# A change to a kernel

A Trainium2 kernel in raw Bass. Each change is traced through the code before it is run; then its result is given, and at the end why.

## The inputs

From the reference program:

~~~python
D_MODEL = 1024
BATCH = 1
SEQ = 256
DEPTH = 1
SSM_EXPAND = 1
D_INNER = SSM_EXPAND * D_MODEL
SSM_HEAD_DIM = 64
SSM_HEADS = D_INNER // SSM_HEAD_DIM
SSM_GROUPS = 4
D_STATE = 128
CONV_K = 4
CONV_DIM = D_INNER + 2 * SSM_GROUPS * D_STATE
SSD_CHUNK = 128
DT_MIN = 1e-3
DT_MAX = 1e-1
NSA_HEAD_DIM = 64
NSA_HEADS = D_MODEL // NSA_HEAD_DIM
NSA_GROUPS = 4
NSA_REP = NSA_HEADS // NSA_GROUPS
NSA_WIDTH = NSA_HEADS * NSA_HEAD_DIM
NSA_KV_WIDTH = NSA_GROUPS * NSA_HEAD_DIM
CMP_BLOCK = 32
CMP_STRIDE = 16
CMP_HIDDEN = 2 * NSA_HEAD_DIM
SEL_BLOCK = 64
SEL_TOPN = 8
WINDOW = 256
Q_BLOCK = 64
N_EXPERTS = 32
TOP_K = 4
D_EXPERT = D_MODEL
SWIGLU_ALPHA = 1.702
SWIGLU_LIMIT = 7.0
NORM_EPS = 1e-5
IN_WIDTHS = (
    D_INNER,
    CONV_DIM,
    SSM_HEADS,
    NSA_WIDTH,
    NSA_KV_WIDTH, NSA_KV_WIDTH,
    NSA_KV_WIDTH, NSA_KV_WIDTH,
    NSA_KV_WIDTH, NSA_KV_WIDTH,
    3 * NSA_HEADS,
    2 * D_MODEL,
)
IN_DIM = int(sum(IN_WIDTHS))
~~~

The reference program's inputs, by name, type and shape:

~~~text
x: float32 [1, 256, 1024]
mix_norm_w: float32 [1, 1024]
w_in: float32 [1, 1024, 7744]
conv_w: float32 [1, 4, 2048]
conv_b: float32 [1, 2048]
dt_bias: float32 [1, 16]
a_log: float32 [1, 16]
d_skip: float32 [1, 16]
ssm_norm_w: float32 [1, 1024]
cmp_pos_k: float32 [1, 32, 64]
cmp_w1_k: float32 [1, 2048, 128]
cmp_w2_k: float32 [1, 128, 64]
cmp_pos_v: float32 [1, 32, 64]
cmp_w1_v: float32 [1, 2048, 128]
cmp_w2_v: float32 [1, 128, 64]
w_branch_ssm: float32 [1, 1024, 1024]
w_branch_nsa: float32 [1, 1024, 1024]
w_out: float32 [1, 1024, 1024]
ffn_norm_w: float32 [1, 1024]
router_w: float32 [1, 1024, 32]
router_b: float32 [1, 32]
w_gate_up: float32 [1, 32, 1024, 2048]
b_gate_up: float32 [1, 32, 2048]
w_down: float32 [1, 32, 1024, 1024]
b_down: float32 [1, 32, 1024]
final_norm_w: float32 [1024]
~~~

## The kernel

This version passes the check below. Parts that the changes do not touch are left out, as marked.

~~~python
from contextlib import ExitStack
import concourse.bass as bass
from concourse import mybir
F32 = mybir.dt.float32
I32 = mybir.dt.int32
U32 = mybir.dt.uint32
ALU = mybir.AluOpType
ACT = mybir.ActivationFunctionType
AX = mybir.AxisListType
P = 128
D = 1024
SEQ = 256
T = SEQ // P
KT = D // P
HEADS = 16
GROUPS = 4
REP = HEADS // GROUPS
DH = 64
CMP_BLOCK, CMP_STRIDE = 32, 16
NCMP = (SEQ - CMP_BLOCK) // CMP_STRIDE + 1
EXPERTS = 32
TOPK = 4
EPS = 1e-5
NEG = -1e30
CAP = 64
RING = 12
SLOT = 2048
OFF_Z, OFF_XBC, OFF_DT, OFF_Q = 0, 1024, 3072, 3088
OFF_KC, OFF_VC, OFF_KS, OFF_VS, OFF_KW, OFF_VW = 4112, 4368, 4624, 4880, 5136, 5392
OFF_NG, OFF_MG = 5648, 5696
UNITS = ([("xbc", m) for m in range(8)] + [("small", 0), ("kc", 0), ("vc", 0), ("ks", 0), ("w1k", 0),
         ("w1v", 0), ("kw", 0), ("vs", 0), ("vw", 0)] + [("q", m) for m in range(4)]
         + [("z", m) for m in range(4)] + [("mg", m) for m in range(8)]
         + [("bs", m) for m in range(4)] + [("bn", m) for m in range(4)] + [("wo", m) for m in range(4)])
NU = len(UNITS)
def token_order():
    u = {x: n for n, x in enumerate(UNITS)}
    out = []
    def unit(kind, m=0):
        out.extend([("H", u[(kind, m)]), ("P", u[(kind, m)])])
    for m in range(8):
# ... lines 42 to 75 left out
    halves = []
    for x in [("mg", m) for m in range(2, 8)] + [("bs", m) for m in range(4)]:
        halves += [("H", u[x]), ("P", u[x])]
    out += [halves.pop(0), ("GN", 3)]
    for k in range(17):
        if k + 2 < 16:
            out.append(("SC", k + 2))
# ... lines 83 to 97 left out
    out.append(("MT", 3))
    for m in range(4):
        unit("wo", m)
    return out
TOKENS = token_order()
def hybrid_block(nc, x, mix_norm_w, w_in, conv_w, conv_b, dt_bias, a_log, d_skip, ssm_norm_w,
                 cmp_pos_k, cmp_w1_k, cmp_w2_k, cmp_pos_v, cmp_w1_v, cmp_w2_v,
                 w_branch_ssm, w_branch_nsa, w_out, ffn_norm_w, router_w, router_b,
                 w_gate_up, b_gate_up, w_down, b_down, final_norm_w, out):
    with ExitStack() as ctx:
        def sb(name, shape, dt=F32):
            return ctx.enter_context(nc.sbuf_tensor(name, shape, dt))
        def sem(name):
            return ctx.enter_context(nc.semaphore(name))
        def part(t, off, *dims):
            n = 1
            for d in dims:
                n *= d
            names = "abcde"[:len(dims)]
            rank = len(t.shape) - 1
            flat = t[:] if rank == 1 else t[:].rearrange(
                "p " + " ".join("wxyz"[:rank]) + " -> p (" + " ".join("wxyz"[:rank]) + ")")
            v = flat[:, off:off + n]
            if len(dims) == 1:
                return v
            return v.rearrange("p (" + " ".join(names) + ") -> p " + " ".join(names),
                               **{c: d for c, d in zip(names[1:], dims[1:])})
        ring = sb("ring", [P, RING, SLOT])
        X = sb("X", [P, T, D])
        HT = sb("HT", [P, KT, SEQ])
        XC = sb("XC", [P, 16, SEQ])
        YV = sb("YV", [P, 8, SEQ])
        ZS = sb("ZS", [P, 8, SEQ])
        XDT = sb("XDT", [P, 3 * D])
        ST = sb("ST", [P, D])
        E = sb("E", [P, 2, 512])
        GM = sb("GM", [P, 2, P])
        EC = sb("EC", [P, 2, 512])
        CTE = sb("CTE", [P, 2, 512])
        TH = sb("TH", [P, 2, 512])
        QT = sb("QT", [P, 8, SEQ])
        KD = sb("KD", [P, 2, GROUPS, SEQ])
        VT = sb("VT", [P, 2, T, 256])
        PR = sb("PR", [P, P])
        PC = sb("PC", [P, P])
        PH = sb("PH", [P, 96])
        IDN = sb("IDN", [P, P])
        UPP = sb("UPP", [P, P])
        UST = sb("UST", [P, P])
        ONE = sb("ONE", [P, P])
        CM = sb("CM", [P, 256])
        CMC = sb("CMC", [P, T, 16])
        IOI = sb("IOI", [P, P], I32)
        IOT = sb("IOT", [P, P])
        EIO = sb("EIO", [P, EXPERTS])
        TH3 = sb("TH3", [P, 3])
        HM = sb("HM", [P, 8])
        W2K = sb("W2K", [P, 2, DH])
        W2V = sb("W2V", [P, DH])
        DTB = sb("DTB", [P, HEADS])
        ALG = sb("ALG", [P, HEADS])
        DCOL = sb("DCOL", [P, 8])
        RB = sb("RB", [P, EXPERTS])
        SM = sb("SM", [P, T, 64])
        DT = sb("DT", [P, 8, T, HEADS])
        ADT = sb("ADT", [P, T, HEADS])
        CS = sb("CS", [P, T, HEADS])
        DE = sb("DE", [P, HEADS])
        NG = sb("NG", [P, T, 48])
        ss = sb("ss", [P, 8])
        HID = sb("HID", [P, 2, GROUPS, 16])
        BDK = sb("BDK", [P, GROUPS, 2, 16])
        AMX = sb("AMX", [P, 3, 4, 4])
        VBD = part(ST, 0, 2, 8, DH)
        PCS = part(E, 0, T, HEADS, 16)
        PCT = part(E, 512, T, 2, P)
        CSR = part(EC, 512, 512)
        BTK = part(ZS, 0, GROUPS, P)
        HIDT = part(ST, 0, 5, P)
        KCP = EC[:].rearrange("p h (m j) -> p h m j", j=8)
        VCP = CTE[:].rearrange("p h (m j) -> p h m j", j=8)
        CST = part(GM, 0, 6, T, HEADS)
        RW_ = part(GM, 0, KT, EXPERTS)
        HVR = part(CTE, 0, 2, 2, REP, 16)
        KC2 = part(ZS, 0, GROUPS, SEQ)
        VC2 = part(ZS, 1024, GROUPS, SEQ)
        HN = part(ZS, 0, T, D)
        OT = part(ZS, 0, 8, SEQ)
        GA = part(XC, 0, T, 2048)
        SQ = EC
        SP = [part(XDT, 0, 2, 2, 256), part(XDT, 1024, 2, 2, 256), part(TH, 0, 2, 2, 256)]
        PTS = part(XDT, 2048, 2, 512)
        MG = GA[:, :, 0:D]
        H2 = part(XC, 0, T, D)
        H2T = part(XC, 2048, KT, SEQ)
        WFF = part(YV, 0, D)
        WFN = part(YV, 1024, D)
        BGU = part(KD, 0, 2048)
        BDN = part(VT, 0, D)
        XTS = part(ZS, 0, KT, 2, CAP)
        SGA = part(ZS, 1024, 512)
        GBU = part(ZS, 1536, 512)
        LBU = part(HT, 0, 512)
        ABU = part(HT, 512, 512)
        ATS = part(HT, 1024, 4, P)
        YSB = part(HT, 1536, 512)
        CTS = part(QT, 0, 2, T, P)
        SPR = part(QT, 512, T, 2, CAP)
        CPR = part(QT, 768, T, 2, P)
        OHE = part(QT, 1280, 2, CAP)
        C2 = part(QT, 1408, 2, T, 2)
        SLT = part(QT, 1424, T, EXPERTS)
        CW = part(QT, 1488, T, EXPERTS)
        MSK = part(QT, 1552, T, EXPERTS)
        LG = part(QT, 1616, T, EXPERTS)
        MX8 = part(QT, 1680, T, 8)
        CWT = part(QT, 1712, T, P)
        OH4 = part(XDT, 0, T, TOPK, EXPERTS)
        OW4 = part(XDT, 256, T, TOPK, EXPERTS)
        RT = part(XDT, 512, 16, T, 8)
        RJ = part(XDT, 1024, T, D)
        IX8 = sb("IX8", [P, T, 8], U32)
        RCI = sb("RCI", [P, 1], I32)
        psum = ctx.enter_context(nc.psum_tensor("psum", [P, 8, 512], F32))
        ring_full = [sem(f"ring_full{i}") for i in range(RING)]
        unit_done = sem("unit_done")
        proj_free = [sem(f"proj_free{i}") for i in range(3)]
        (x_in, rows_in, small_in, late_in, const_done, dve_own, act_own, pool_own, hn_ready, ht_full,
         ht_act, ht_dve, par_full, par_ready, hv_done, th_ready, th_used, xd_done, sm_ready, dt_e, dt_w,
         dt_l, adt_ready, s1_full, cs_ready, de_ready, xt_full, xdt_ready, bt_ready, xde_ready, a_full,
# ... lines 228 to 248 left out
        loads = {u: 2 if UNITS[u][0] == "small" else 1 for u in range(NU)}
        full_at, slot_total = {}, [0] * RING
        for u in range(NU):
            slot_total[u % RING] += 16 * loads[u]
            full_at[u] = slot_total[u % RING]
        bank_of, freed, uses = {}, {}, [0] * 3
        n = 0
        for u, (kind, _) in enumerate(UNITS):
# ... lines 257 to 259 left out
            uses[n % 3] += 1
            n += 1
        def slot_view(u, *dims):
            return part(ring, (u % RING) * SLOT, *dims)
        def bank(b, *dims, off=0):
            n = 1
            for d in dims:
                n *= d
            v = psum[:, b, off:off + n]
            if len(dims) == 1:
                return v
            names = "abcde"[:len(dims)]
            return v.rearrange("p (" + " ".join(names) + ") -> p " + " ".join(names),
                               **{c: d for c, d in zip(names[1:], dims[1:])})
        at_unit = {x: n for n, x in enumerate(UNITS)}
        def taken(eng, kind, m=0):
            u = at_unit[(kind, m)]
            eng.wait_ge(proj_free[bank_of[u]], freed[u] + 1)
        class Own:
            def __init__(self, eng, s):
                self.eng, self.s, self.n = eng, s, 0
            def mark(self, ins):
                self.n += 1
                ins.then_inc(self.s, 1)
            def settle(self):
                self.eng.wait_ge(self.s, self.n)
        EX2 = EXPERTS // 2
        def rounds(eng):
            eng.wait_ge(round_ready, 1)
            r = eng.value_load(RCI[0:1, 0:1], min_val=1, max_val=4)
            return r
        block = ctx.enter_context(nc.Block())
        @block.sync
        def _(sp):
            sp.dma_start(X[:], x[0].rearrange("(t p) d -> p t d", p=P)).then_inc(x_in, 16)
            def w_cols(w, c0, n):
                return w[0, :, c0:c0 + n].rearrange("(k p) n -> p k n", p=P)
            first = {"z": OFF_Z, "xbc": OFF_XBC, "q": OFF_Q, "kc": OFF_KC, "vc": OFF_VC, "ks": OFF_KS,
                     "vs": OFF_VS, "kw": OFF_KW, "vw": OFF_VW, "mg": OFF_MG}
            for u, (kind, m) in enumerate(UNITS):
                if u >= RING:
                    sp.wait_ge(unit_done, u - RING + 1)
                full = ring_full[u % RING]
                if kind == "small":
                    v = slot_view(u, KT, 64)
                    sp.dma_start(v[:, :, 0:16], w_cols(w_in, OFF_DT, 16)).then_inc(full, 16)
                    sp.dma_start(v[:, :, 16:64], w_cols(w_in, OFF_NG, 48)).then_inc(full, 16)
                elif kind in ("w1k", "w1v"):
                    w1 = cmp_w1_k if kind == "w1k" else cmp_w1_v
                    sp.dma_start(slot_view(u, 16, P), w1[0].rearrange("(k p) n -> p k n", p=P)).then_inc(full, 16)
                else:
                    w = {"bs": w_branch_ssm, "bn": w_branch_nsa, "wo": w_out}.get(kind, w_in)
                    sp.dma_start(slot_view(u, KT, 256), w_cols(w, first.get(kind, 0) + 256 * m, 256)
                                 ).then_inc(full, 16)
            def expert(e, n):
                for j in range(RING):
                    sp.wait_ge(unit_done, n * RING + (NU + j - RING + 1))
                    s = (NU + j) % RING
                    if j < 8:
                        src = w_gate_up[0, e, P * j:P * j + P, :].rearrange("(k p) n -> p k n", p=P)
                        dst = part(ring, s * SLOT, 1, 2048)
                    else:
                        src = w_down[0, e, 256 * (j - 8):256 * (j - 8) + 256, :].rearrange("(k p) n -> p k n", p=P)
                        dst = part(ring, s * SLOT, 2, 1024)
                    sp.dma_start(dst, src).then_inc(ring_full[s], 16)
            expert(0, 0)
            r = rounds(sp)
            with sp.Fori(1, r * EXPERTS) as n:
                expert(n % EXPERTS, n)
            sp.wait_ge(norm_ready, 1)
            sp.dma_start(out[0].rearrange("(t p) d -> p t d", p=P), RJ).then_inc(stored, 16)
            sp.wait_ge(stored, 16)
        @block.gpsimd
        def _(pool):
            own = Own(pool, pool_own)
            g = nc.gpsimd
# ... lines 336 to 420 left out
        def _(pe):
            mm = nc.tensor.matmul
            def tr(o, i):
                return nc.tensor.transpose(o, i, IDN[:, :])
            pe.wait_ge(const_done, 1)
            pe.wait_ge(rows_in, 16 * 6)
            tr(bank(4, P), PR[:]).then_inc(par_full, 1)
            for b in range(4):
                for kk in range(2):
                    for t in range(T):
                        if b == 0 and kk == 0:
                            pe.wait_ge(hn_ready, t + 1)
                        ins = tr(bank(b, 2, T, P)[:, kk, t], HN[:, t, P * (2 * b + kk):P * (2 * b + kk + 1)])
                ins.then_inc(ht_full, 1)
            pe.wait_ge(const_done, 2)
            def half_unit(u, half):
                kind, m = UNITS[u]
                b = bank_of[u]
                if half == 0:
                    if kind == "xbc" and m == 0:
                        pe.wait_ge(ht_act, 2)
                        pe.wait_ge(ht_dve, 2)
                    if freed[u]:
                        pe.wait_ge(proj_free[b], freed[u])
                    if kind == "bs" and m == 0:
                        pe.wait_ge(yn_ready, 4)
                    if kind == "bn" and m == 0:
                        pe.wait_ge(pv_read, 16)
                    if kind == "wo" and m == 0:
                        pe.wait_ge(mt_ready, 4)
                    pe.wait_ge(ring_full[u % RING], full_at[u])
                src = {"bs": YV[:], "bn": OT}.get(kind, HT[:])
                feature_major = kind in ("xbc", "kc", "vc", "ks", "kw", "q", "z")
                nco = 64 if kind == "small" else 256
                w = slot_view(u, KT, nco)
                rows = slice(P * half, P * half + P)
                for k in range(KT):
                    if feature_major:
                        ins = mm(bank(b, 2, SEQ)[:, half], w[:, k, rows], src[:, k, :],
                                 start=(k == 0), stop=(k == KT - 1))
                    else:
                        ins = mm(bank(b, 2, nco)[:, half], src[:, k, rows], w[:, k, :],
                                 start=(k == 0), stop=(k == KT - 1))
                if half == 1:
                    ins.then_inc(unit_done, 1)
            for kind, k in TOKENS:
                if kind == "H":
# ... lines 468 to 490 left out
                elif kind == "HID":
                    pe.wait_ge(kcp_ready, 4)
                    for kv in ("w1k", "w1v"):
                        pe.wait_ge(ring_full[at_unit[(kv, 0)] % RING], full_at[at_unit[(kv, 0)]])
                    for j in range(16):
                        for kv, src in ((0, KCP), (1, VCP)):
                            w1 = slot_view(at_unit[("w1v" if kv else "w1k", 0)], 16, P)
                            ins = mm(psum[64 * kv:64 * kv + 64, 7, 0:P], src[:, j // 8, :, j % 8], w1[:, j],
                                     start=(j == 0), stop=(j == 15))
                            if j == 15:
                                ins.then_inc(unit_done, 1)
                elif kind == "HT":
                    pe.wait_ge(hid_act, 1)
# ... lines 504 to 629 left out
                elif kind == "PV":
# ... lines 631 to 637 left out
                    else:
                        pe.wait_ge(pv_read, k)
                    pe.wait_ge(pt_act, k + 1)
                    pe.wait_ge(pt_dve, k + 1)
# ... lines 642 to 652 left out
                elif kind == "MT":
                    pe.wait_ge(mg_ready, k + 1)
                    if k >= 2:
                        pe.wait_ge(mt_ready, k - 1)
                    for kk in range(2):
                        for t in range(T):
                            ins = tr(bank(3 + k % 2, 2, T, P)[:, kk, t],
# ... lines 660 to 670 left out
            for t in range(T):
                for k in range(KT):
                    ins = mm(bank(7, EXPERTS, off=EXPERTS * t), H2T[:, k, P * t:P * t + P], RW_[:, k, :],
                             start=(k == 0), stop=(k == KT - 1))
            ins.then_inc(rt_full, 1)
            pe.wait_ge(msk_ready, 1)
            mm(bank(3, EXPERTS), UST[:], MSK[:, 0], start=True, stop=True)
            mm(bank(3, EXPERTS, off=32), ONE[:], MSK[:, 0], start=True, stop=False)
            mm(bank(3, EXPERTS, off=32), UST[:], MSK[:, 1], start=False, stop=True)
            mm(bank(3, EXPERTS, off=64), ONE[:], MSK[:, 0], start=True, stop=False)
            mm(bank(3, EXPERTS, off=64), ONE[:], MSK[:, 1], start=False, stop=True).then_inc(rk_full, 1)
            for t in range(T):
                ins = tr(bank(4, T, P)[0:EXPERTS, t], CW[:, t])
            ins.then_inc(cwt_full, 1)
            def gather():
                for k in range(KT):
                    for t in range(T):
                        ins = mm(bank(5 + k // 4, P, off=P * (k % 4)), H2[:, t, P * k:P * k + P],
                                 SPR[:, t].rearrange("p a b -> p (a b)"), start=(t == 0), stop=(t == T - 1))
                ins.then_inc(xte_full, 1)
            def combine(n, s):
                pe.wait_ge(o_read, n * 2 + 1)
                for t in range(T):
                    for h in range(2):
                        r = slice(64 * h, 64 * h + 64)
                        ins = mm(psum[:, 3 + 2 * t + h, :], CTS[r, 1 - s, t], YSB[r, :], start=True, stop=True)
                    ins.then_inc(o_full, 1)
# ... lines 698 to 709 left out
            with pe.Fori(0, r * EX2) as i:
                for s in range(2):
# ... lines 712 to 717 left out
                        mm(psum[64 * (c % 2):64 * (c % 2) + 64, c // 2, :], OHE[0:EXPERTS, s],
                           BGU[0:EXPERTS, 512 * c:512 * c + 512], start=True, stop=False)
                    for k in range(KT):
                        slot = (NU + k) % RING
                        pe.wait_ge(ring_full[slot], n * 16 + (slot_total[slot] + 16))
                        for c in range(4):
                            ins = mm(psum[64 * (c % 2):64 * (c % 2) + 64, c // 2, :], XTS[:, k, s],
                                     ring[:, slot, 512 * c:512 * c + 512], start=False, stop=(k == KT - 1))
                        ins.then_inc(unit_done, 1)
                    pe.wait_ge(at_ready, n + 1)
                    for t in range(T):
# ... lines 729 to 736 left out
                    ins.then_inc(at_full, 1)
                    pe.wait_ge(at_ready, n + 2)
                    for k in range(KT):
                        slot = (NU + 8 + k // 2) % RING
                        if s == 1 and k == 4:
                            pe.wait_ge(prep_done, i + 2)
                            pe.wait_ge(o_read, n * 2 + 3)
                            gather()
                        if k % 2 == 0:
                            pe.wait_ge(ring_full[slot], n * 16 + (slot_total[slot] + 16))
                        q, hf = k // 4, (k // 2) % 2
                        lhs = ATS[:, 2 * q + k % 2, 64 * hf:64 * hf + 64]
# ... lines 749 to 752 left out
                        if k % 2:
                            ins.then_inc(unit_done, 1)
            pe.wait_ge(y_ready, r * EXPERTS + 1)
            pe.wait_ge(ct_ready, r * EXPERTS)
            combine(r * EXPERTS, 0)
        @block.scalar
        def _(act):
# ... lines 760 to 779 left out
            for t in range(T):
                a(part(YV, D * t, D), X[:, t], ACT.Square, accum_out=ss[:, t:t + 1]).then_inc(ss_ready, 1)
            act.wait_ge(dve_own, 1)
            a(ss[:, 2:4], ss[:, 0:2], ACT.Sqrt).then_inc(sq_root, 1)
            act.wait_ge(par_ready, 1)
            for b in (0, 2):
                act.wait_ge(ht_full, b + 1)
                for kk in range(2):
                    ins = a(HT[:, 2 * b + kk], bank(b, 2, SEQ)[:, kk], ACT.Copy,
                            scale=PC[:, 2 * b + kk:2 * b + kk + 1])
                ins.then_inc(ht_act, 1)
            act.wait_ge(ht_dve, 2)
            n_th = 0
            for kind, k in TOKENS:
                if kind == "P":
                    what, m = UNITS[k]
                    if what in ("w1k", "w1v", "small", "vs", "bs", "bn", "wo"):
                        continue
                    b = bank_of[k]
                    pv = bank(b, 2, SEQ)
                    act.wait_ge(unit_done, k + 1)
                    if what == "xbc":
                        for f in range(2):
# ... lines 803 to 892 left out
                elif kind == "CP":
                    act.wait_ge(cp_full, 1)
                    a(PCT[:], bank(5, T, 2, P), ACT.Copy).then_inc(cp_read, 1)
                elif kind == "SC":
                    b, nk = k % 3, P * (k // 8 + 1)
# ... lines 898 to 904 left out
                elif kind == "PT":
                    n = 2 * P * (k // 8 + 1)
                    act.wait_ge(pt_full, k + 1)
                    if k >= 1:
                        act.wait_ge(pv_full, k)
                    a(PTS[:, 0, 0:n], psum[:, 5, 0:n], ACT.Copy).then_inc(pt_act, 1)
                elif kind == "PV":
                    t, j = k // 8, k % 8
                    act.wait_ge(pv_full, k + 1)
                    a(OT[:, j, P * t:P * t + P], bank(7, P), ACT.Copy).then_inc(pv_read, 1)
                elif kind == "MT":
                    act.wait_ge(mt_full, k + 1)
                    a(HT[:, 2 * k:2 * k + 2].rearrange("p a b -> p (a b)"), psum[:, 3 + k % 2], ACT.Copy,
                      scale=0.5).then_inc(mt_ready, 1)
            act.wait_ge(mg_ready, 4)
            act.wait_ge(unit_done, NU - 4)
            act.dma_start(RW_, router_w[0].rearrange("(k p) e -> p k e", p=P)).then_inc(late_in, 16)
            act.dma_start(WFF, ffn_norm_w[0].partition_broadcast(P)).then_inc(late_in, 16)
            act.dma_start(WFN, final_norm_w.partition_broadcast(P)).then_inc(late_in, 16)
            act.dma_start(BGU[0:EXPERTS, :], b_gate_up[0]).then_inc(late_in, 16)
            act.dma_start(BDN[0:EXPERTS, :], b_down[0]).then_inc(late_in, 16)
            act.wait_ge(x2_ready, 4)
            for t in range(T):
                a(RJ[:, t], X[:, t], ACT.Square, accum_out=ss[:, t:t + 1]).then_inc(ss_ready, 1)
            act.wait_ge(lg_ready, 1)
            a(ss[:, 2:4], ss[:, 0:2], ACT.Sqrt).then_inc(sq_root, 1)
            for b in (0, 2):
                act.wait_ge(h2t_full, b + 1)
# ... lines 933 to 938 left out
            ins.then_inc(te_ready, 1)
            def tokens_in():
                for b in range(2):
                    ins = a(XTS[:, 4 * b:4 * b + 4].rearrange("p a b c -> p (a b c)"), psum[:, 5 + b], ACT.Copy)
                ins.then_inc(xte_ready, 1)
# ... lines 944 to 949 left out
            with act.Fori(0, r * EX2) as i:
                for s in range(2):
                    n = i * 2 + s
                    act.wait_ge(ct_full, n + 1)
                    a(CTS[:, s], bank(7, T, P), ACT.Copy).then_inc(ct_ready, 1)
                    act.wait_ge(g_ready, n + 1)
                    a(SGA, GBU, ACT.Sigmoid, scale=1.702).then_inc(sig_ready, 1)
                    act.wait_ge(at_full, n + 1)
                    a(ATS.rearrange("p a b -> p (a b)"), psum[:, 7], ACT.Copy).then_inc(at_ready, 1)
                    if s == 1:
                        act.wait_ge(xte_full, i + 2)
                        tokens_in()
                    act.wait_ge(unit_done, n * RING + (NU + RING))
                    a(YSB, psum[:, 2], ACT.Copy).then_inc(y_ready, 1)
            act.wait_ge(final_in, 1)
            for t in range(T):
                a(RJ[:, t], X[:, t], ACT.Square, accum_out=ss[:, t:t + 1]).then_inc(ss_ready, 1)
            act.wait_ge(lg_ready, 3)
            a(ss[:, 2:4], ss[:, 0:2], ACT.Sqrt).then_inc(sq_root, 1)
        @block.vector
        def _(dve):
            own = Own(dve, dve_own)
            v = nc.vector
            def inv_rms(n, done):
                dve.wait_ge(ss_ready, 2 * n)
                done(v.tensor_scalar(ss[:, 0:2], ss[:, 0:2], 1.0 / D, EPS, ALU.mult, ALU.add))
                dve.wait_ge(sq_root, n)
                own.mark(v.reciprocal(ss[:, 4:6], ss[:, 2:4]))
                own.settle()
            inv_rms(1, own.mark)
            for t in range(T):
                v.tensor_scalar(HN[:, t], X[:, t], ss[:, 4 + t:5 + t], None, ALU.mult).then_inc(hn_ready, 1)
            own.mark(v.memset(ss[:, 6:7], EPS))
            dve.wait_ge(par_full, 1)
# ... lines 984 to 986 left out
            own.mark(v.tensor_scalar(PH[:, 80:88], PC[:, 8:16], 0.5, None, ALU.mult))
            own.settle()
            dve.sem_inc(par_ready, 1)
            for b in (1, 3):
                dve.wait_ge(ht_full, b + 1)
                for kk in range(2):
                    ins = v.tensor_scalar(HT[:, 2 * b + kk], bank(b, 2, SEQ)[:, kk],
                                          PC[:, 2 * b + kk:2 * b + kk + 1], None, ALU.mult)
                ins.then_inc(ht_dve, 1)
            n_th = 0
            for kind, k in TOKENS:
                if kind == "P":
                    what, m = UNITS[k]
                    if what in ("w1k", "w1v", "kc", "vc", "ks", "kw", "vw", "q", "mg"):
                        continue
                    b = bank_of[k]
                    pv = bank(b, 2, SEQ)
                    dve.wait_ge(unit_done, k + 1)
                    if what == "xbc":
                        dve.wait_ge(hv_done, m + 1)
# ... lines 1007 to 1318 left out
                def go(k, ins):
                    ins.then_inc(dve_own, 1)
                    return ins
# ... lines 1322 to 1335 left out
            PREP = 12
# ... lines 1337 to 1386 left out
_INS = ['x', 'mix_norm_w', 'w_in', 'conv_w', 'conv_b', 'dt_bias', 'a_log', 'd_skip', 'ssm_norm_w',
# ... lines 1388 to 1390 left out
def kernel(**inputs):
# ... lines 1392 to 1397 left out
    for name in _INS:
        a = _np.ascontiguousarray(inputs[name])
        arrays[f"in_{name}_dram"] = a
        args.append(nc.dram_tensor(f"in_{name}_dram", a.shape, _mybir.dt.from_np(a.dtype), kind="ExternalInput").ap())
    args.append(nc.dram_tensor("out_0_dram", (1, 256, 1024), _mybir.dt.float32, kind="ExternalOutput").ap())
# ... lines 1403 to 1406 left out
~~~

## The check

Each version is built for the chip and then run in the instruction-level simulator with its race detector on. The run must end, and the outputs must be finite and agree with the reference within bounds. A version can fail by a data race, a semaphore race, a deadlock, NaN or inf, wrong values, a read of memory that it has not written, or a refusal by the build. The simulator fills memory that was never written with NaN and refuses most reads of bytes that still belong to an earlier tile.

## Change 1, to the kernel above

~~~diff
--- before.py
+++ after.py
@@ -4,6 +4,7 @@
 F32 = mybir.dt.float32
 I32 = mybir.dt.int32
 U32 = mybir.dt.uint32
+F32R = mybir.dt.float32r
 ALU = mybir.AluOpType
 ACT = mybir.ActivationFunctionType
 AX = mybir.AxisListType
@@ -24,6 +25,9 @@
 NEG = -1e30
 CAP = 64
 RING = 12
+STREAM = 4
+EXTRA = 4
+SPLITS = 3
 SLOT = 2048
 OFF_Z, OFF_XBC, OFF_DT, OFF_Q = 0, 1024, 3072, 3088
 OFF_KC, OFF_VC, OFF_KS, OFF_VS, OFF_KW, OFF_VW = 4112, 4368, 4624, 4880, 5136, 5392
@@ -33,6 +37,7 @@
          + [("z", m) for m in range(4)] + [("mg", m) for m in range(8)]
          + [("bs", m) for m in range(4)] + [("bn", m) for m in range(4)] + [("wo", m) for m in range(4)])
 NU = len(UNITS)
+SPLIT_UNITS = [u for u, (kind, _) in enumerate(UNITS) if kind not in ("small", "w1k", "w1v")]
 def token_order():
     u = {x: n for n, x in enumerate(UNITS)}
     out = []
@@ -76,7 +81,7 @@
     halves = []
     for x in [("mg", m) for m in range(2, 8)] + [("bs", m) for m in range(4)]:
         halves += [("H", u[x]), ("P", u[x])]
-    out += [halves.pop(0), ("GN", 3)]
+    out += [halves.pop(0), ("GN", 3), ("YS", 0)]
     for k in range(17):
         if k + 2 < 16:
             out.append(("SC", k + 2))
@@ -98,7 +103,14 @@
     out.append(("MT", 3))
     for m in range(4):
         unit("wo", m)
-    return out
+    order = [("W", SPLIT_UNITS[SPLITS - 1])]
+    for token in out:
+        order.append(token)
+        if token[0] == "P" and token[1] in SPLIT_UNITS:
+            i = SPLIT_UNITS.index(token[1]) + SPLITS
+            if i < len(SPLIT_UNITS):
+                order.append(("W", SPLIT_UNITS[i]))
+    return order
 TOKENS = token_order()
 def hybrid_block(nc, x, mix_norm_w, w_in, conv_w, conv_b, dt_bias, a_log, d_skip, ssm_norm_w,
                  cmp_pos_k, cmp_w1_k, cmp_w2_k, cmp_pos_v, cmp_w1_v, cmp_w2_v,
@@ -122,16 +134,24 @@
                 return v
             return v.rearrange("p (" + " ".join(names) + ") -> p " + " ".join(names),
                                **{c: d for c, d in zip(names[1:], dims[1:])})
+        def at_place(name, shape, place, dt=F32R):
+            return nc.alloc_sbuf_tensor_at(name, shape, dt, offset=place)
+        ring_at = -(-nc.sbuf_base // 32) * 32
         ring = sb("ring", [P, RING, SLOT])
         X = sb("X", [P, T, D])
+        ht_at = -(-nc.sbuf_base // 32) * 32
         HT = sb("HT", [P, KT, SEQ])
         XC = sb("XC", [P, 16, SEQ])
+        yv_at = -(-nc.sbuf_base // 32) * 32
         YV = sb("YV", [P, 8, SEQ])
+        zs_at = -(-nc.sbuf_base // 32) * 32
         ZS = sb("ZS", [P, 8, SEQ])
         XDT = sb("XDT", [P, 3 * D])
+        st_at = -(-nc.sbuf_base // 32) * 32
         ST = sb("ST", [P, D])
         E = sb("E", [P, 2, 512])
         GM = sb("GM", [P, 2, P])
+        ec_at = -(-nc.sbuf_base // 32) * 32
         EC = sb("EC", [P, 2, 512])
         CTE = sb("CTE", [P, 2, 512])
         TH = sb("TH", [P, 2, 512])
@@ -168,6 +188,21 @@
         HID = sb("HID", [P, 2, GROUPS, 16])
         BDK = sb("BDK", [P, GROUPS, 2, 16])
         AMX = sb("AMX", [P, 3, 4, 4])
+        print("BASES", ring_at, ht_at, yv_at, zs_at, st_at, ec_at, nc.sbuf_base)
+        slot_at = [ring_at + 4 * SLOT * i for i in range(RING)]
+        HTL = at_place("HTL", [P, KT, SEQ], slot_at[STREAM])
+        OTL = at_place("OTL", [P, KT, SEQ], slot_at[STREAM + 1])
+        WH = [at_place(f"WH{i}", [P, SLOT], slot_at[STREAM + 2 + i]) for i in range(SPLITS)]
+        WL = [at_place(f"WL{i}", [P, SLOT], slot_at[STREAM + 2 + SPLITS + i]) for i in range(SPLITS)]
+        HTH = at_place("HTH", [P, KT, SEQ], ht_at)
+        OTH = at_place("OTH", [P, KT, SEQ], zs_at)
+        YSH = at_place("YSH", [P, KT, SEQ], ec_at)
+        YSL = at_place("YSL", [P, KT, SEQ], yv_at)
+        WHF = [part(ring, (STREAM + 2 + i) * SLOT, SLOT) for i in range(SPLITS)]
+        YSHF = at_place("YSHF", [P, KT, SEQ], ec_at, F32)
+        HTLF = part(ring, STREAM * SLOT, KT, SEQ)
+        extra = [part(XDT, D, SLOT), at_place("extra1", [P, SLOT], st_at, F32)[:],
+                 YSHF[:].rearrange("p a b -> p (a b)"), part(XC, SLOT, SLOT)]
         VBD = part(ST, 0, 2, 8, DH)
         PCS = part(E, 0, T, HEADS, 16)
         PCT = part(E, 512, T, 2, P)
@@ -215,12 +250,16 @@
         OH4 = part(XDT, 0, T, TOPK, EXPERTS)
         OW4 = part(XDT, 256, T, TOPK, EXPERTS)
         RT = part(XDT, 512, 16, T, 8)
-        RJ = part(XDT, 1024, T, D)
+        SQX = part(XC, 2048, T, D)
+        RJ = part(ring, 0, T, D)
         IX8 = sb("IX8", [P, T, 8], U32)
         RCI = sb("RCI", [P, 1], I32)
         psum = ctx.enter_context(nc.psum_tensor("psum", [P, 8, 512], F32))
         ring_full = [sem(f"ring_full{i}") for i in range(RING)]
+        extra_full = [sem(f"extra_full{i}") for i in range(EXTRA)]
         unit_done = sem("unit_done")
+        wh_ready, wl_ready, ys_high, ys_ready, ht_low, mt_low, ot_high = [sem(n) for n in (
+            "wh_ready wl_ready ys_high ys_ready ht_low mt_low ot_high").split()]
         proj_free = [sem(f"proj_free{i}") for i in range(3)]
         (x_in, rows_in, small_in, late_in, const_done, dve_own, act_own, pool_own, hn_ready, ht_full,
          ht_act, ht_dve, par_full, par_ready, hv_done, th_ready, th_used, xd_done, sm_ready, dt_e, dt_w,
@@ -249,8 +288,8 @@
         loads = {u: 2 if UNITS[u][0] == "small" else 1 for u in range(NU)}
         full_at, slot_total = {}, [0] * RING
         for u in range(NU):
-            slot_total[u % RING] += 16 * loads[u]
-            full_at[u] = slot_total[u % RING]
+            slot_total[u % STREAM] += 16 * loads[u]
+            full_at[u] = slot_total[u % STREAM]
         bank_of, freed, uses = {}, {}, [0] * 3
         n = 0
         for u, (kind, _) in enumerate(UNITS):
@@ -260,7 +299,7 @@
             uses[n % 3] += 1
             n += 1
         def slot_view(u, *dims):
-            return part(ring, (u % RING) * SLOT, *dims)
+            return part(ring, (u % STREAM) * SLOT, *dims)
         def bank(b, *dims, off=0):
             n = 1
             for d in dims:
@@ -297,9 +336,12 @@
             first = {"z": OFF_Z, "xbc": OFF_XBC, "q": OFF_Q, "kc": OFF_KC, "vc": OFF_VC, "ks": OFF_KS,
                      "vs": OFF_VS, "kw": OFF_KW, "vw": OFF_VW, "mg": OFF_MG}
             for u, (kind, m) in enumerate(UNITS):
-                if u >= RING:
-                    sp.wait_ge(unit_done, u - RING + 1)
-                full = ring_full[u % RING]
+                if u >= STREAM:
+                    if u - STREAM in SPLIT_UNITS:
+                        sp.wait_ge(wl_ready, SPLIT_UNITS.index(u - STREAM) + 1)
+                    else:
+                        sp.wait_ge(unit_done, u - STREAM + 1)
+                full = ring_full[u % STREAM]
                 if kind == "small":
                     v = slot_view(u, KT, 64)
                     sp.dma_start(v[:, :, 0:16], w_cols(w_in, OFF_DT, 16)).then_inc(full, 16)
@@ -311,21 +353,45 @@
                     w = {"bs": w_branch_ssm, "bn": w_branch_nsa, "wo": w_out}.get(kind, w_in)
                     sp.dma_start(slot_view(u, KT, 256), w_cols(w, first.get(kind, 0) + 256 * m, 256)
                                  ).then_inc(full, 16)
-            def expert(e, n):
-                for j in range(RING):
-                    sp.wait_ge(unit_done, n * RING + (NU + j - RING + 1))
-                    s = (NU + j) % RING
-                    if j < 8:
-                        src = w_gate_up[0, e, P * j:P * j + P, :].rearrange("(k p) n -> p k n", p=P)
-                        dst = part(ring, s * SLOT, 1, 2048)
+            def load(e, s, j):
+                own_slot = s == 1 and j < EXTRA
+                dst = extra[j] if own_slot else part(ring, j * SLOT, SLOT)
+                if j < 8:
+                    src = w_gate_up[0, e, P * j:P * j + P, :].rearrange("(k p) n -> p k n", p=P)
+                    dst = dst.rearrange("p (k n) -> p k n", k=1)
+                else:
+                    src = w_down[0, e, 256 * (j - 8):256 * (j - 8) + 256, :].rearrange("(k p) n -> p k n", p=P)
+                    dst = dst.rearrange("p (k n) -> p k n", k=2)
+                sp.dma_start(dst, src).then_inc(extra_full[j] if own_slot else ring_full[j], 16)
+            for j in range(RING):
+                if j < STREAM:
+                    last = max(u for u in range(NU) if u % STREAM == j)
+                    sp.wait_ge(wl_ready, SPLIT_UNITS.index(last) + 1)
+                elif j == STREAM + 1:
+                    sp.wait_ge(unit_done, at_unit[("bn", 3)] + 1)
+                else:
+                    sp.wait_ge(unit_done, NU)
+                load(0, 0, j)
+            for j in range(RING):
+                if j < EXTRA:
+                    if j in (0, 1):
+                        sp.wait_ge(pv_read, 16)
+                    elif j == 2:
+                        sp.wait_ge(unit_done, at_unit[("bs", 3)] + 1)
                     else:
-                        src = w_down[0, e, 256 * (j - 8):256 * (j - 8) + 256, :].rearrange("(k p) n -> p k n", p=P)
-                        dst = part(ring, s * SLOT, 2, 1024)
-                    sp.dma_start(dst, src).then_inc(ring_full[s], 16)
-            expert(0, 0)
+                        sp.wait_ge(rt_full, 1)
+                else:
+                    sp.wait_ge(unit_done, NU + j + 1)
+                load(1, 1, j)
             r = rounds(sp)
-            with sp.Fori(1, r * EXPERTS) as n:
-                expert(n % EXPERTS, n)
+            with sp.Fori(1, r * EX2) as i:
+                for s in range(2):
+                    for j in range(RING):
+                        if j < EXTRA:
+                            sp.wait_ge(unit_done, i * (2 * RING) + (NU + (s - 2) * RING + j + 1))
+                        else:
+                            sp.wait_ge(unit_done, i * (2 * RING) + (NU + (s - 1) * RING + j + 1))
+                        load((i % EX2) * 2 + s, s, j)
             sp.wait_ge(norm_ready, 1)
             sp.dma_start(out[0].rearrange("(t p) d -> p t d", p=P), RJ).then_inc(stored, 16)
             sp.wait_ge(stored, 16)
@@ -437,30 +503,42 @@
                 kind, m = UNITS[u]
                 b = bank_of[u]
                 if half == 0:
-                    if kind == "xbc" and m == 0:
-                        pe.wait_ge(ht_act, 2)
-                        pe.wait_ge(ht_dve, 2)
                     if freed[u]:
                         pe.wait_ge(proj_free[b], freed[u])
                     if kind == "bs" and m == 0:
-                        pe.wait_ge(yn_ready, 4)
+                        pe.wait_ge(ys_ready, 1)
                     if kind == "bn" and m == 0:
                         pe.wait_ge(pv_read, 16)
-                    if kind == "wo" and m == 0:
-                        pe.wait_ge(mt_ready, 4)
-                    pe.wait_ge(ring_full[u % RING], full_at[u])
-                src = {"bs": YV[:], "bn": OT}.get(kind, HT[:])
                 feature_major = kind in ("xbc", "kc", "vc", "ks", "kw", "q", "z")
-                nco = 64 if kind == "small" else 256
-                w = slot_view(u, KT, nco)
+                high, low = {"bs": (YSH, YSL), "bn": (OTH, OTL)}.get(kind, (HTH, HTL))
                 rows = slice(P * half, P * half + P)
-                for k in range(KT):
-                    if feature_major:
-                        ins = mm(bank(b, 2, SEQ)[:, half], w[:, k, rows], src[:, k, :],
-                                 start=(k == 0), stop=(k == KT - 1))
-                    else:
-                        ins = mm(bank(b, 2, nco)[:, half], src[:, k, rows], w[:, k, :],
-                                 start=(k == 0), stop=(k == KT - 1))
+                if kind == "small":
+                    if half == 0:
+                        pe.wait_ge(ring_full[u % STREAM], full_at[u])
+                    w = slot_view(u, KT, 64)
+                    for n, src in enumerate((HT, HTLF)):
+                        for k in range(KT):
+                            ins = mm(bank(b, 2, 64)[:, half], src[:, k, rows], w[:, k, :],
+                                     start=(n == 0 and k == 0), stop=(n == 1 and k == KT - 1))
+                else:
+                    i = SPLIT_UNITS.index(u)
+                    wh, wl = part(WH[i % SPLITS], 0, KT, 256), part(WL[i % SPLITS], 0, KT, 256)
+                    if half == 0:
+                        pe.wait_ge(wh_ready, i + 1)
+                    for n, (w, src) in enumerate(((wh, high), (wh, low), (wl, high))):
+                        if n == 2 and half == 0:
+                            pe.wait_ge(wl_ready, i + 1)
+                        for k in range(KT):
+                            if u == 0 and half == 0 and n < 2 and k % 2 == 0:
+                                pe.wait_ge((ht_act, ht_low)[n], k // 2 + 1)
+                            if u == at_unit[("wo", 0)] and half == 0 and n < 2 and k % 2 == 0:
+                                pe.wait_ge((mt_ready, mt_low)[n], k // 2 + 1)
+                            if feature_major:
+                                ins = mm(bank(b, 2, SEQ)[:, half], w[:, k, rows], src[:, k, :],
+                                         start=(n == 0 and k == 0), stop=(n == 2 and k == KT - 1))
+                            else:
+                                ins = mm(bank(b, 2, 256)[:, half], src[:, k, rows], w[:, k, :],
+                                         start=(n == 0 and k == 0), stop=(n == 2 and k == KT - 1))
                 if half == 1:
                     ins.then_inc(unit_done, 1)
             for kind, k in TOKENS:
@@ -491,7 +569,7 @@
                 elif kind == "HID":
                     pe.wait_ge(kcp_ready, 4)
                     for kv in ("w1k", "w1v"):
-                        pe.wait_ge(ring_full[at_unit[(kv, 0)] % RING], full_at[at_unit[(kv, 0)]])
+                        pe.wait_ge(ring_full[at_unit[(kv, 0)] % STREAM], full_at[at_unit[(kv, 0)]])
                     for j in range(16):
                         for kv, src in ((0, KCP), (1, VCP)):
                             w1 = slot_view(at_unit[("w1v" if kv else "w1k", 0)], 16, P)
@@ -653,7 +731,7 @@
                 elif kind == "MT":
                     pe.wait_ge(mg_ready, k + 1)
                     if k >= 2:
-                        pe.wait_ge(mt_ready, k - 1)
+                        pe.wait_ge(mt_low, k - 1)
                     for kk in range(2):
                         for t in range(T):
                             ins = tr(bank(3 + k % 2, 2, T, P)[:, kk, t],
@@ -718,11 +796,18 @@
                         mm(psum[64 * (c % 2):64 * (c % 2) + 64, c // 2, :], OHE[0:EXPERTS, s],
                            BGU[0:EXPERTS, 512 * c:512 * c + 512], start=True, stop=False)
                     for k in range(KT):
-                        slot = (NU + k) % RING
-                        pe.wait_ge(ring_full[slot], n * 16 + (slot_total[slot] + 16))
+                        if k >= EXTRA:
+                            w = part(ring, k * SLOT, SLOT)
+                            pe.wait_ge(ring_full[k], n * 16 + (slot_total[k] + 16))
+                        elif s == 0:
+                            w = part(ring, k * SLOT, SLOT)
+                            pe.wait_ge(ring_full[k], i * 16 + (slot_total[k] + 16))
+                        else:
+                            w = extra[k]
+                            pe.wait_ge(extra_full[k], i * 16 + 16)
                         for c in range(4):
                             ins = mm(psum[64 * (c % 2):64 * (c % 2) + 64, c // 2, :], XTS[:, k, s],
-                                     ring[:, slot, 512 * c:512 * c + 512], start=False, stop=(k == KT - 1))
+                                     w[:, 512 * c:512 * c + 512], start=False, stop=(k == KT - 1))
                         ins.then_inc(unit_done, 1)
                     pe.wait_ge(at_ready, n + 1)
                     for t in range(T):
@@ -737,7 +822,7 @@
                     ins.then_inc(at_full, 1)
                     pe.wait_ge(at_ready, n + 2)
                     for k in range(KT):
-                        slot = (NU + 8 + k // 2) % RING
+                        slot = 8 + k // 2
                         if s == 1 and k == 4:
                             pe.wait_ge(prep_done, i + 2)
                             pe.wait_ge(o_read, n * 2 + 3)
@@ -781,17 +866,29 @@
                 a(part(YV, D * t, D), X[:, t], ACT.Square, accum_out=ss[:, t:t + 1]).then_inc(ss_ready, 1)
             act.wait_ge(dve_own, 1)
             a(ss[:, 2:4], ss[:, 0:2], ACT.Sqrt).then_inc(sq_root, 1)
+            def split(u):
+                i = SPLIT_UNITS.index(u)
+                act.wait_ge(ring_full[u % STREAM], full_at[u])
+                if i >= SPLITS:
+                    act.wait_ge(unit_done, SPLIT_UNITS[i - SPLITS] + 1)
+                a(WH[i % SPLITS][:], slot_view(u, SLOT), ACT.Copy).then_inc(wh_ready, 1)
+            split(0)
             act.wait_ge(par_ready, 1)
-            for b in (0, 2):
+            for b in range(4):
                 act.wait_ge(ht_full, b + 1)
                 for kk in range(2):
-                    ins = a(HT[:, 2 * b + kk], bank(b, 2, SEQ)[:, kk], ACT.Copy,
+                    ins = a(HTH[:, 2 * b + kk], bank(b, 2, SEQ)[:, kk], ACT.Copy,
                             scale=PC[:, 2 * b + kk:2 * b + kk + 1])
                 ins.then_inc(ht_act, 1)
-            act.wait_ge(ht_dve, 2)
+            split(1)
             n_th = 0
             for kind, k in TOKENS:
-                if kind == "P":
+                if kind == "W":
+                    split(k)
+                elif kind == "YS":
+                    act.wait_ge(yn_ready, 4)
+                    a(YSH[:], YV[:], ACT.Copy).then_inc(ys_high, 1)
+                elif kind == "P":
                     what, m = UNITS[k]
                     if what in ("w1k", "w1v", "small", "vs", "bs", "bn", "wo"):
                         continue
@@ -911,10 +1008,10 @@
                 elif kind == "PV":
                     t, j = k // 8, k % 8
                     act.wait_ge(pv_full, k + 1)
-                    a(OT[:, j, P * t:P * t + P], bank(7, P), ACT.Copy).then_inc(pv_read, 1)
+                    a(OTH[:, j, P * t:P * t + P], bank(7, P), ACT.Copy).then_inc(ot_high, 1)
                 elif kind == "MT":
                     act.wait_ge(mt_full, k + 1)
-                    a(HT[:, 2 * k:2 * k + 2].rearrange("p a b -> p (a b)"), psum[:, 3 + k % 2], ACT.Copy,
+                    a(HTH[:, 2 * k:2 * k + 2].rearrange("p a b -> p (a b)"), psum[:, 3 + k % 2], ACT.Copy,
                       scale=0.5).then_inc(mt_ready, 1)
             act.wait_ge(mg_ready, 4)
             act.wait_ge(unit_done, NU - 4)
@@ -925,7 +1022,7 @@
             act.dma_start(BDN[0:EXPERTS, :], b_down[0]).then_inc(late_in, 16)
             act.wait_ge(x2_ready, 4)
             for t in range(T):
-                a(RJ[:, t], X[:, t], ACT.Square, accum_out=ss[:, t:t + 1]).then_inc(ss_ready, 1)
+                a(SQX[:, t], X[:, t], ACT.Square, accum_out=ss[:, t:t + 1]).then_inc(ss_ready, 1)
             act.wait_ge(lg_ready, 1)
             a(ss[:, 2:4], ss[:, 0:2], ACT.Sqrt).then_inc(sq_root, 1)
             for b in (0, 2):
@@ -963,7 +1060,7 @@
                     a(YSB, psum[:, 2], ACT.Copy).then_inc(y_ready, 1)
             act.wait_ge(final_in, 1)
             for t in range(T):
-                a(RJ[:, t], X[:, t], ACT.Square, accum_out=ss[:, t:t + 1]).then_inc(ss_ready, 1)
+                a(SQX[:, t], X[:, t], ACT.Square, accum_out=ss[:, t:t + 1]).then_inc(ss_ready, 1)
             act.wait_ge(lg_ready, 3)
             a(ss[:, 2:4], ss[:, 0:2], ACT.Sqrt).then_inc(sq_root, 1)
         @block.vector
@@ -987,15 +1084,40 @@
             own.mark(v.tensor_scalar(PH[:, 80:88], PC[:, 8:16], 0.5, None, ALU.mult))
             own.settle()
             dve.sem_inc(par_ready, 1)
-            for b in (1, 3):
-                dve.wait_ge(ht_full, b + 1)
+            def split(u):
+                i = SPLIT_UNITS.index(u)
+                dve.wait_ge(wh_ready, i + 1)
+                v.tensor_tensor(WL[i % SPLITS][:], slot_view(u, SLOT), WHF[i % SPLITS], ALU.subtract
+                                ).then_inc(wl_ready, 1)
+            for b in range(4):
+                dve.wait_ge(ht_act, b + 1)
                 for kk in range(2):
-                    ins = v.tensor_scalar(HT[:, 2 * b + kk], bank(b, 2, SEQ)[:, kk],
-                                          PC[:, 2 * b + kk:2 * b + kk + 1], None, ALU.mult)
-                ins.then_inc(ht_dve, 1)
+                    j = 2 * b + kk
+                    ins = v.scalar_tensor_tensor(out=HTL[:, j], in0=bank(b, 2, SEQ)[:, kk],
+                                                 scalar=PC[:, j:j + 1], in1=HT[:, j], op0=ALU.mult,
+                                                 op1=ALU.subtract)
+                ins.then_inc(ht_low, 1)
+            split(0)
+            split(1)
             n_th = 0
             for kind, k in TOKENS:
-                if kind == "P":
+                if kind == "W":
+                    split(k)
+                elif kind == "YS":
+                    dve.wait_ge(ys_high, 1)
+                    v.tensor_tensor(YSL[:], YV[:], YSHF[:], ALU.subtract).then_inc(ys_ready, 1)
+                elif kind == "PV":
+                    t, j = k // 8, k % 8
+                    dve.wait_ge(ot_high, k + 1)
+                    v.tensor_tensor(OTL[:, j, P * t:P * t + P], bank(7, P), OT[:, j, P * t:P * t + P],
+                                    ALU.subtract).then_inc(pv_read, 1)
+                elif kind == "MT":
+                    dve.wait_ge(mt_ready, k + 1)
+                    v.scalar_tensor_tensor(out=HTL[:, 2 * k:2 * k + 2].rearrange("p a b -> p (a b)"),
+                                           in0=psum[:, 3 + k % 2], scalar=0.5,
+                                           in1=HT[:, 2 * k:2 * k + 2].rearrange("p a b -> p (a b)"),
+                                           op0=ALU.mult, op1=ALU.subtract).then_inc(mt_low, 1)
+                elif kind == "P":
                     what, m = UNITS[k]
                     if what in ("w1k", "w1v", "kc", "vc", "ks", "kw", "vw", "q", "mg"):
                         continue
~~~

### Trace

1. Hunks in order.
 - Constants: STREAM=4, EXTRA=4, SPLITS=3, SPLIT_UNITS. Tokens gain `("YS", 0)` and `("W", u)`.
 - Buffers: HTL, OTL, WH0-2, WL0-2 placed on ring slots 4, 5, 6-8, 9-11. HTH, OTH, YSH, YSL alias HT, ZS, EC+CTE, YV. `extra` holds four weight slots. SQX and RJ move.
 - Semaphores: extra_full, wh_ready, wl_ready, ys_high, ys_ready, ht_low, mt_low, ot_high.
 - SP: streaming on four slots; expert loads rewritten.
 - PE: three-pass split matmuls; waits on ht_act/ht_dve replaced; expert slots re-indexed.
 - ACT: `split`, all four HT banks, YS, OTH, HTH.
 - DVE: `split`, HTL residuals, YS, PV, MT.

2. Placement sizes. HTL is 8 * 256 = 2048 floats, one slot. Slots used are 4, 5, 6, 7, 8, 9, 10, 11, within 12. YSH needs 2048 floats at `ec_at`: EC 1024 plus CTE 1024. `extra1` at `st_at` covers ST 1024 plus E 1024. `part(XDT, D, SLOT)` covers 1024..3072 of 3072. All bounds hold. `slot_view` now stays in slots 0-3, clear of the placed tensors.

3. Do the stream counters add up? Unit 0 gives `slot_total[0]` 16, and `full_at[4]` is 32. Slot 0 is refilled for unit 4 after `wl_ready` 1, which follows the DVE's read of unit 0 and, through wh_ready, the ACT's read. Unit 44 in slot 0 waits for unit 40's index 37, wl_ready 38. Slots 4-11 keep a total of 0, so `n * 16 + (slot_total[k] + 16)` gives 16 for the first expert. The counts agree.

4. Can the W tokens block? Split i waits for `unit_done` of index i-3 and stands after that unit's P token. Index 13 (vw, unit 16) stands after P of ks. Its load waits for `unit_done` 13, which is HID's w1k increment. HID needs `kcp_ready` 4. If the ACT or DVE supplies that after P of ks, a cycle exists. The deciding lines of token_order and the kcp_ready producers are left out, so this stays open and is not counted as a finding.

5. The HT start: bank ownership. PE transposes HN into banks 0-3 and increments ht_full after each. ACT then does, per bank b, `a(HTH[:, 2 * b + kk], bank(b, 2, SEQ)[:, kk], ...)` and increments ht_act. The DVE does `dve.wait_ge(ht_act, b + 1)` and then reads the same bank again, `in0=bank(b, 2, SEQ)[:, kk]`, before incrementing ht_low. ACT and DVE are ordered on each bank, so those two do not collide. The bank is finished with only at ht_low b+1.

6. Which bank does unit 0 write, and what precedes its first write? In half_unit, `b = bank_of[u]` indexes both `proj_free[b]`, a list of three, and `bank(b, 2, SEQ)`. Therefore b is 0, 1 or 2, and each of those banks held HT transposes. The assignment itself is left out; `uses[n % 3]` with n=0 points to 0, but the argument needs only the range.
 The removed block was `pe.wait_ge(ht_act, 2)` and `pe.wait_ge(ht_dve, 2)`, which together held PE until all four banks had been read. Now half 0 of unit 0 waits for `wh_ready` 1 and then, at n=0, k=0, for `ht_act` 1. It issues `mm(..., start=True)` into columns 0-255 of bank b. The wait on `ht_low` 1 is reached only at n=1, k=0, after eight matmuls into that bank.

7. Does another wait order that matmul after the DVE read? `freed[0]` is the first use of its bank, so `if freed[u]` is expected to be false, and proj_free counts evacuations of projections, not HT reads. `wh_ready` 1 comes from ACT's `split(0)`, before ACT reads any HT bank. `const_done` 2 precedes the token loop and is not an HTL signal. ACT's ht_act 1 releases the PE and the DVE at the same time.
 With b=0: PE writes bank 0, while the DVE reads bank 0 for HTL[:, 0] and HTL[:, 1]. With b=1 or 2, PE would write before even ACT's ht_act 2 or 3. No choice of b is safe. The Trainium skill's PSUM page states that a TensorE write and a VectorE read on the same bank and quadrant at once is PSUM_COLLISION, not arbitrated by the chip. The matmul fills 128 rows, so the quadrants coincide as well. Here even the bytes coincide: kk=0 covers columns 0-255. This is a fault.

8. Later waits of the same kind. wo unit 0 waits for mt_ready k//2+1 first; MT uses banks 3 and 4, not 0-2, so its projection bank is not the one the DVE reads. MT k>=2 waits for mt_low k-1, the DVE's last read. PV's pv_read is now incremented by the DVE after ot_high, covering both reads of bank 7. The ordering there is intact.

9. YS: ACT waits for yn_ready 4, writes YSH; the DVE waits for ys_high and subtracts from YV in place at equal addresses. PE's bs waits for ys_ready. `extra[2]` over EC+CTE loads after bs 3 is done.

10. Expert loop. Loop i=1, s=0, j=0: 24 + 45 - 24 + 1 = 46, the first expert's slot 0 consumed. s=1, j=0: 24 + 45 - 12 + 1 = 58, the second expert's extra[0] consumed. j=4, s=0: 24 + 45 - 12 + 5 = 62, the second expert's slot 4 consumed. These are right. In the last trip i = 16r-1, the loads match the PE's 32r experts. `extra[3]` lies over H2T, loaded after rt_full 1, the last printed H2T read. SQX shares those bytes only before H2T and after final_in.

11. Operands: the rounded tensors WH, HTH and YSH come from ACT Copy, WL and HTL from the DVE; each DVE instruction takes at most one PSUM tensor. Nothing printed points to a refusal.

12. Weighing. The unordered write of unit 0's bank against the DVE's HTL read is at the very first projection and holds for any bank number the list allows. A wrong HTL would follow, but the race is met first. The possible wait cycle at vw comes later and rests on unseen lines. The forecast is a data race on a PSUM bank.

Verdict before the run: it fails with a data race (chance of passing: 6 in 100).

### Result

The version read memory that it had not written, or went out of bounds.

~~~text
RuntimeError: Attempt to read data for sbuf tensor HT (id: 8) accessed memory that's potentially conflicting with
  - HTH_57 (line 138, 
~~~

## Trying a fix

The message, cut after "line 138,", says a read named HT touched bytes held by HTH_57; line 138 is the alloc_sbuf_tensor_at call. ACT writes `HTH[:, 2 * b + kk]` and increments ht_act; the DVE then reads those bytes as `in1=HT[:, j]`. The change placed HTH over HT and kept reading the old tensor. A repair must read through the tensor that wrote, as F32: the `small` matmul cannot simply switch its operand to F32R. The same slip stands at WHF, HTLF, YSHF in YS, OT in PV and HT in MT. Those reads get F32 bitcasts of the writers; YSHF stays for DMA. Steps 6 and 7 also stand: unit 0 must wait for ht_low of its bank before its first write.

~~~diff
--- before.py
+++ after.py
@@ -199,7 +199,10 @@
         YSH = at_place("YSH", [P, KT, SEQ], ec_at)
         YSL = at_place("YSL", [P, KT, SEQ], yv_at)
-        WHF = [part(ring, (STREAM + 2 + i) * SLOT, SLOT) for i in range(SPLITS)]
+        WHF = [w[:].bitcast(F32) for w in WH]
+        HTHF = HTH[:].bitcast(F32)
+        OTHF = OTH[:].bitcast(F32)
+        YSHR = YSH[:].bitcast(F32)
         YSHF = at_place("YSHF", [P, KT, SEQ], ec_at, F32)
-        HTLF = part(ring, STREAM * SLOT, KT, SEQ)
+        HTLF = HTL[:].bitcast(F32)
         extra = [part(XDT, D, SLOT), at_place("extra1", [P, SLOT], st_at, F32)[:],
                  YSHF[:].rearrange("p a b -> p (a b)"), part(XC, SLOT, SLOT)]
@@ -506,4 +509,6 @@
                     if freed[u]:
                         pe.wait_ge(proj_free[b], freed[u])
+                    if u == 0:
+                        pe.wait_ge(ht_low, b + 1)
                     if kind == "bs" and m == 0:
                         pe.wait_ge(ys_ready, 1)
@@ -517,5 +522,5 @@
                         pe.wait_ge(ring_full[u % STREAM], full_at[u])
                     w = slot_view(u, KT, 64)
-                    for n, src in enumerate((HT, HTLF)):
+                    for n, src in enumerate((HTHF, HTLF)):
                         for k in range(KT):
                             ins = mm(bank(b, 2, 64)[:, half], src[:, k, rows], w[:, k, :],
@@ -1095,5 +1100,5 @@
                     j = 2 * b + kk
                     ins = v.scalar_tensor_tensor(out=HTL[:, j], in0=bank(b, 2, SEQ)[:, kk],
-                                                 scalar=PC[:, j:j + 1], in1=HT[:, j], op0=ALU.mult,
+                                                 scalar=PC[:, j:j + 1], in1=HTHF[:, j], op0=ALU.mult,
                                                  op1=ALU.subtract)
                 ins.then_inc(ht_low, 1)
@@ -1106,9 +1111,9 @@
                 elif kind == "YS":
                     dve.wait_ge(ys_high, 1)
-                    v.tensor_tensor(YSL[:], YV[:], YSHF[:], ALU.subtract).then_inc(ys_ready, 1)
+                    v.tensor_tensor(YSL[:], YV[:], YSHR, ALU.subtract).then_inc(ys_ready, 1)
                 elif kind == "PV":
                     t, j = k // 8, k % 8
                     dve.wait_ge(ot_high, k + 1)
-                    v.tensor_tensor(OTL[:, j, P * t:P * t + P], bank(7, P), OT[:, j, P * t:P * t + P],
+                    v.tensor_tensor(OTL[:, j, P * t:P * t + P], bank(7, P), OTHF[:, j, P * t:P * t + P],
                                     ALU.subtract).then_inc(pv_read, 1)
                 elif kind == "MT":
@@ -1116,5 +1121,5 @@
                     v.scalar_tensor_tensor(out=HTL[:, 2 * k:2 * k + 2].rearrange("p a b -> p (a b)"),
                                            in0=psum[:, 3 + k % 2], scalar=0.5,
-                                           in1=HT[:, 2 * k:2 * k + 2].rearrange("p a b -> p (a b)"),
+                                           in1=HTHF[:, 2 * k:2 * k + 2].rearrange("p a b -> p (a b)"),
                                            op0=ALU.mult, op1=ALU.subtract).then_inc(mt_low, 1)
                 elif kind == "P":
~~~

Each F32 read of a rounded tensor now names its writer, and no buffer moves. The new wait lets unit 0 write bank b only after the DVE's ht_low b+1, which needs nothing from the projections, so it adds no cycle. Risks are the bitcast of a placed tensor, an unprinted read of HT or ring with the same slip, and the wait cycle at vw left open in step 4. Passing is somewhat more likely than not. Chance of passing: 62 in 100.

The patched version passed the check.

The pass confirms that F32 bitcasts of the writing tensors are accepted. It does not show which of the swapped reads needed one, nor that the added `ht_low` wait was needed, since nothing tested a hunk alone. The patched version was not run on a chip. The split stays whole; given up is the overlap of unit 0's first matmuls with the DVE's read of their bank. The wait cycle at vw that step 4 left open turned on left-out lines; the run ended without a deadlock.

## Why change 1 failed

The deciding rule comes from the check's statement and the message: in most reads, this one included, bytes last written as one tensor may not be read as another, even when the addresses match. Before the change ACT and DVE wrote HT under its own name, and PE read it under that name.

On this fault only the checker objects: the Trainium skill's SBUF page describes an operand as one start address with steps, with no tensor name, and `ht_act` orders the read. That assumes HT starts at `ht_at`; the message shows overlap only. The bitcast moves no data; it gives the checker the owner it wants.

The bank overlap is a separate matter, which no run reported: unit 0's first matmul overwrites bytes of its bank that the DVE still has to read, so PE may write there only after that read is done. Before the change, the removed waits on `ht_act` and `ht_dve` had held PE until the HT banks were read.

The trace in hindsight. Step 2 measured the sizes of the placed tensors and found that "All bounds hold", never asking under which name each is read. Step 5 quoted ACT's `HTH[:, 2 * b + kk]` and DVE's `in0=bank(b, 2, SEQ)[:, kk]` but skipped `in1=HT[:, j]` in that same DVE instruction. Step 9 similarly passed over `YSHF`, a second handle over YSH, and step 11 looked only at engines and PSUM operands. Its conclusion, "Nothing printed points to a refusal", did not hold for the simulator. Laying the writer's name beside the reader's, against the stated refusal to read bytes of an earlier tile, would have shown it.

The hazard of steps 6 and 7 stands in the failing version's code. The patched version closes it with `pe.wait_ge(ht_low, b + 1)` for `u == 0`, whichever of the three banks unit 0 uses. Ranking it first in step 12 was wrong: the name fault is what the run stopped on.

To carry over. When a change lays a second tensor over an existing one, list for each read the name under which those bytes were last written; this checker refuses most reads through the old handle even at the same address. A bitcast of the writing tensor was accepted here.
